# Tail of the GpSimd stream in the MoE phase: ordering of index staging, output-row waits and the last two scatters

A Trainium2 kernel in raw Bass, reviewed for correctness before it was run.

## The reference

~~~python
import math
import jax, jax.numpy as jnp
from jax import lax
import numpy as np
D_MODEL = 1024
BATCH = 1
SEQ = 1024
DEPTH = 2
N_META = 16
N_A_LAYERS = DEPTH // 2
N_B_LAYERS = DEPTH - N_A_LAYERS
SSM_GROUP = 16
SSM_GROUPS = D_MODEL // SSM_GROUP
SSM_STATE = 64
DT_MIN = 1e-3
DT_MAX = 1e-1
HEAD_DIM = 64
N_Q_HEADS = D_MODEL // HEAD_DIM
N_KV_HEADS = 4
GQA_GROUP = N_Q_HEADS // N_KV_HEADS
KV_DIM = N_KV_HEADS * HEAD_DIM
WINDOW = 128
BLOCK = 128
PAD_FRONT = BLOCK - N_META
NEG = -1e30
N_EXPERT_GROUPS = 4
EXPERTS_PER_GROUP = 8
N_EXPERTS = N_EXPERT_GROUPS * EXPERTS_PER_GROUP
TOP_K = 2
D_EXPERT = D_MODEL // 2
MOE_BLOCK = 128
RMS_EPS = 1e-6
kernel_name = 'yoco_s5_swa_sink_hier_moe'
F32 = jnp.float32
def rmsnorm(x, g):
    xf = x.astype(F32)
    y = xf * lax.rsqrt(jnp.mean(xf * xf, axis=-1, keepdims=True) + RMS_EPS)
    return (y * g.astype(F32)).astype(x.dtype)
def s5_mixer(u, a_re, a_im, log_dt, b_re, b_im, c_re, c_im, d_skip, w_glu):
    bsz, L, _ = u.shape
    uf = u.astype(F32)
    ug = uf.reshape(bsz, L, SSM_GROUPS, SSM_GROUP).astype(jnp.complex64)
    lam = lax.complex(a_re.astype(F32), a_im.astype(F32))
    dt = jnp.exp(log_dt.astype(F32))[:, None]
    a_bar = jnp.exp(lam * dt)
    b = lax.complex(b_re.astype(F32), b_im.astype(F32))
    b_bar = ((a_bar - 1.0) / lam)[:, :, None] * b
    bu = jnp.einsum('blgc,gpc->blgp', ug, b_bar)
    a_seq = jnp.broadcast_to(a_bar, bu.shape)
    def combine(e1, e2):
        a1, s1 = e1
        a2, s2 = e2
        return a2 * a1, a2 * s1 + s2
    _, states = lax.associative_scan(combine, (a_seq, bu), axis=1)
    c = lax.complex(c_re.astype(F32), c_im.astype(F32))
    y = jnp.einsum('blgp,gcp->blgc', states, c).real.reshape(bsz, L, D_MODEL)
    z = jax.nn.gelu(y + d_skip.astype(F32) * uf).astype(u.dtype)
    val, gate = jnp.split(z @ w_glu, 2, axis=-1)
    return val * jax.nn.sigmoid(gate)
def to_blocks(t):
    t = jnp.pad(t, ((0, 0), (PAD_FRONT, 0)) + ((0, 0),) * (t.ndim - 2))
    return t.reshape((t.shape[0], t.shape[1] // BLOCK, BLOCK) + t.shape[2:])
def band_keys(tb):
    prev = jnp.pad(tb, ((0, 0), (1, 0), (0, 0), (0, 0), (0, 0)))[:, :-1]
    return jnp.concatenate([prev, tb], axis=2)
def shared_kv(h, w_kv, b_kv):
    bsz, L, _ = h.shape
    k, v = jnp.split(h @ w_kv + b_kv, 2, axis=-1)
    k = k.reshape(bsz, L, N_KV_HEADS, HEAD_DIM)
    v = v.reshape(bsz, L, N_KV_HEADS, HEAD_DIM)
    k_band = band_keys(to_blocks(k))
    v_band = band_keys(to_blocks(v))
    return k_band, v_band, k[:, :N_META], v[:, :N_META]
def swa_sink_attention(h, w_q, b_q, sinks, w_o, b_o, k_band, v_band, k_meta, v_meta):
    bsz, L, _ = h.shape
    q = (h @ w_q + b_q).reshape(bsz, L, N_KV_HEADS, GQA_GROUP, HEAD_DIM)
    qb = to_blocks(q)
    nb = qb.shape[1]
    scale = HEAD_DIM ** -0.5
    s_band = jnp.einsum('bnqkgd,bnskd->bnkgqs', qb, k_band).astype(F32) * scale
    s_meta = jnp.einsum('bnqkgd,bmkd->bnkgqm', qb, k_meta).astype(F32) * scale
    qpos = jnp.arange(nb)[:, None] * BLOCK + jnp.arange(BLOCK)[None, :]
    kpos = jnp.arange(nb)[:, None] * BLOCK - BLOCK + jnp.arange(2 * BLOCK)[None, :]
    diff = qpos[:, :, None] - kpos[:, None, :]
    band_ok = (kpos[:, None, :] >= BLOCK) & (diff >= 0) & (diff < WINDOW)
    mpos = PAD_FRONT + jnp.arange(N_META)
    meta_ok = mpos[None, None, :] <= qpos[:, :, None]
    s_band = jnp.where(band_ok[None, :, None, None], s_band, NEG)
    s_meta = jnp.where(meta_ok[None, :, None, None], s_meta, NEG)
    sink = sinks.astype(F32).reshape(1, 1, N_KV_HEADS, GQA_GROUP, 1, 1)
    sink = jnp.broadcast_to(sink, s_meta.shape[:-1] + (1,))
    probs = jax.nn.softmax(jnp.concatenate([sink, s_meta, s_band], axis=-1), axis=-1)
    p_meta = probs[..., 1:1 + N_META].astype(v_band.dtype)
    p_band = probs[..., 1 + N_META:].astype(v_band.dtype)
    o = (jnp.einsum('bnkgqm,bmkd->bnqkgd', p_meta, v_meta)
         + jnp.einsum('bnkgqs,bnskd->bnqkgd', p_band, v_band))
    o = o.reshape(bsz, nb * BLOCK, D_MODEL)[:, PAD_FRONT:]
    return o @ w_o + b_o
def hier_moe(h, w_grp, b_grp, w_exp, b_exp, w_gate, w_up, w_down):
    bsz, L, D = h.shape
    t = h.reshape(-1, D)
    T = t.shape[0]
    grp_prob = jax.nn.softmax((t @ w_grp + b_grp).astype(F32), axis=-1)
    p_g, g_idx = lax.top_k(grp_prob, 1)
    exp_logits = (t @ w_exp + b_exp).astype(F32).reshape(T, N_EXPERT_GROUPS, EXPERTS_PER_GROUP)
    sel_idx = jnp.broadcast_to(g_idx[:, :, None], (T, 1, EXPERTS_PER_GROUP))
    sel_logits = jnp.take_along_axis(exp_logits, sel_idx, axis=1)[:, 0]
    q_top, e_local = lax.top_k(jax.nn.softmax(sel_logits, axis=-1), TOP_K)
    q_top = q_top / jnp.sum(q_top, axis=-1, keepdims=True)
    gates = p_g * q_top
    experts = g_idx * EXPERTS_PER_GROUP + e_local
    n_assign = T * TOP_K
    flat_e = experts.reshape(-1)
    flat_tok = jnp.repeat(jnp.arange(T), TOP_K)
    flat_gate = gates.reshape(-1)
    order = jnp.argsort(flat_e)
    se = flat_e[order]
    stok = flat_tok[order]
    sgate = flat_gate[order]
    counts = jnp.bincount(flat_e, length=N_EXPERTS)
    padded = (counts + MOE_BLOCK - 1) // MOE_BLOCK * MOE_BLOCK
    pad_end = jnp.cumsum(padded)
    pad_start = pad_end - padded
    start = jnp.cumsum(counts) - counts
    dest = pad_start[se] + jnp.arange(n_assign) - start[se]
    n_rows = (n_assign // MOE_BLOCK + 1 + N_EXPERTS) * MOE_BLOCK
    n_blk = n_rows // MOE_BLOCK
    row_tok = jnp.full((n_rows,), T, dtype=jnp.int32).at[dest].set(stok)
    t_pad = jnp.concatenate([t, jnp.zeros((1, D), t.dtype)], axis=0)
    xb = t_pad[row_tok].reshape(n_blk, MOE_BLOCK, D)
    blk_e = jnp.minimum(jnp.searchsorted(pad_end, jnp.arange(n_blk) * MOE_BLOCK, side='right'),
                        N_EXPERTS - 1)
    def run_block(args):
        xblk, e = args
        hid = jax.nn.silu(xblk @ w_gate[e]) * (xblk @ w_up[e])
        return hid @ w_down[e]
    yb = lax.map(run_block, (xb, blk_e)).reshape(n_rows, D)
    contrib = yb[dest] * sgate[:, None].astype(yb.dtype)
    out = jnp.zeros_like(t).at[stok].add(contrib)
    return out.reshape(bsz, L, D)
def setup_inputs(seed: int = 0) -> dict:
    key = jax.random.key(seed)
    ks = iter(jax.random.split(key, 40))
    nrm = lambda shape, s: jax.random.normal(next(ks), shape, F32) * s
    G, P, C = SSM_GROUPS, SSM_STATE, SSM_GROUP
    a_im0 = jnp.pi * jnp.arange(P, dtype=F32)
    return {
        'x': nrm((BATCH, SEQ, D_MODEL), 1.0),
        'meta_tokens': nrm((N_META, D_MODEL), 1.0),
        'norm_mix': 1.0 + nrm((DEPTH, D_MODEL), 0.02),
        'norm_ffn': 1.0 + nrm((DEPTH, D_MODEL), 0.02),
        'norm_kv': 1.0 + nrm((D_MODEL,), 0.02),
        'norm_final': 1.0 + nrm((D_MODEL,), 0.02),
        'ssm_a_re': -0.5 * jnp.exp(nrm((N_A_LAYERS, G, P), 0.05)),
        'ssm_a_im': a_im0 + nrm((N_A_LAYERS, G, P), 0.01),
        'ssm_log_dt': jax.random.uniform(next(ks), (N_A_LAYERS, G), F32,
                                         minval=math.log(DT_MIN), maxval=math.log(DT_MAX)),
        'ssm_b_re': nrm((N_A_LAYERS, G, P, C), (2 * C) ** -0.5),
        'ssm_b_im': nrm((N_A_LAYERS, G, P, C), (2 * C) ** -0.5),
        'ssm_c_re': nrm((N_A_LAYERS, G, C, P), P ** -0.5),
        'ssm_c_im': nrm((N_A_LAYERS, G, C, P), P ** -0.5),
        'ssm_d': nrm((N_A_LAYERS, D_MODEL), 1.0),
        'ssm_w_glu': nrm((N_A_LAYERS, D_MODEL, 2 * D_MODEL), D_MODEL ** -0.5),
        'w_kv': nrm((D_MODEL, 2 * KV_DIM), D_MODEL ** -0.5),
        'b_kv': nrm((2 * KV_DIM,), 0.01),
        'w_q': nrm((N_B_LAYERS, D_MODEL, D_MODEL), D_MODEL ** -0.5),
        'b_q': nrm((N_B_LAYERS, D_MODEL), 0.01),
        'attn_sinks': nrm((N_B_LAYERS, N_Q_HEADS), 1.0),
        'w_o': nrm((N_B_LAYERS, D_MODEL, D_MODEL), D_MODEL ** -0.5),
        'b_o': nrm((N_B_LAYERS, D_MODEL), 0.01),
        'moe_w_grp': nrm((DEPTH, D_MODEL, N_EXPERT_GROUPS), D_MODEL ** -0.5),
        'moe_b_grp': nrm((DEPTH, N_EXPERT_GROUPS), 0.01),
        'moe_w_exp': nrm((DEPTH, D_MODEL, N_EXPERTS), D_MODEL ** -0.5),
        'moe_b_exp': nrm((DEPTH, N_EXPERTS), 0.01),
        'moe_w_gate': nrm((DEPTH, N_EXPERTS, D_MODEL, D_EXPERT), D_MODEL ** -0.5),
        'moe_w_up': nrm((DEPTH, N_EXPERTS, D_MODEL, D_EXPERT), D_MODEL ** -0.5),
        'moe_w_down': nrm((DEPTH, N_EXPERTS, D_EXPERT, D_MODEL), D_EXPERT ** -0.5),
    }
def reference(x, meta_tokens, norm_mix, norm_ffn, norm_kv, norm_final,
              ssm_a_re, ssm_a_im, ssm_log_dt, ssm_b_re, ssm_b_im, ssm_c_re, ssm_c_im,
              ssm_d, ssm_w_glu, w_kv, b_kv, w_q, b_q, attn_sinks, w_o, b_o,
              moe_w_grp, moe_b_grp, moe_w_exp, moe_b_exp, moe_w_gate, moe_w_up, moe_w_down):
    bsz = x.shape[0]
    meta = jnp.broadcast_to(meta_tokens[None].astype(x.dtype), (bsz, N_META, D_MODEL))
    h = jnp.concatenate([meta, x], axis=1)
    shared = None
    for layer in range(DEPTH):
        if layer < N_A_LAYERS:
            i = layer
            h = h + s5_mixer(rmsnorm(h, norm_mix[layer]), ssm_a_re[i], ssm_a_im[i], ssm_log_dt[i],
                             ssm_b_re[i], ssm_b_im[i], ssm_c_re[i], ssm_c_im[i],
                             ssm_d[i], ssm_w_glu[i])
        else:
            if shared is None:
                shared = shared_kv(rmsnorm(h, norm_kv), w_kv, b_kv)
            j = layer - N_A_LAYERS
            k_band, v_band, k_meta, v_meta = shared
            h = h + swa_sink_attention(rmsnorm(h, norm_mix[layer]), w_q[j], b_q[j], attn_sinks[j],
                                       w_o[j], b_o[j], k_band, v_band, k_meta, v_meta)
        h = h + hier_moe(rmsnorm(h, norm_ffn[layer]), moe_w_grp[layer], moe_b_grp[layer],
                         moe_w_exp[layer], moe_b_exp[layer], moe_w_gate[layer],
                         moe_w_up[layer], moe_w_down[layer])
    h = rmsnorm(h, norm_final)
    return h[:, N_META:]
_drawn_inputs = setup_inputs
def setup_inputs(seed=0):
    import zlib
    import numpy as np
    out = dict(_drawn_inputs(seed))
    spreads = {}
    factors = {'norm_kv': 3.253,
     'norm_final': 7.325,
     'ssm_a_re': 39.04,
     'b_q': 6.917,
     'attn_sinks': 5.462,
     'b_kv': 6.367,
     'b_o': 5.643}
    for name, (base, spread) in spreads.items():
        noise = np.random.default_rng([zlib.crc32(name.encode()), seed]).standard_normal(out[name].shape)
        drawn = base * np.exp(spread * noise) if base else spread * noise
        out[name] = __import__('jax').numpy.asarray(drawn.astype(out[name].dtype))
    for name, factor in factors.items():
        out[name] = (out[name] * factor).astype(out[name].dtype)
    return out
~~~

## The kernel before

This version passed the check below.

Parts that the change does not touch are left out, as marked.

~~~python
import math
from contextlib import ExitStack
import numpy as np
import concourse.bass as bass
from concourse import mybir
F32 = mybir.dt.float32
F32R = mybir.dt.float32r
F16 = mybir.dt.float16
I32 = mybir.dt.int32
U32 = mybir.dt.uint32
ALU = mybir.AluOpType
ACT = mybir.ActivationFunctionType
AX = mybir.AxisListType
D = 1024
SEQ = 1024
N_META = 16
T_ALL = SEQ + N_META
P = 128
DC = D // P
XT = SEQ // P
EPS = 1e-6
G = 64
C = 16
S = 64
J = G // 2
L = 8
NCH = T_ALL // L
BLK = 13
NBLK = NCH // BLK
HW = (2 * L - 1) * C
LOG2E = 1.4426950408889634
LN2_A, LN2_B = 0.693359375, -2.12194440e-4
TWO_PI_A = 6.28125
TWO_PI_B = 2 * math.pi - TWO_PI_A
ROUND = 12582912.0
FACT = [1.0 / math.factorial(n) for n in range(8)]
W_KV = 4
N_YC = 4
RAW_AT = (229344 - 6 * 8192) // 256 * 256
TILE_ORDER = (0, XT) + tuple(range(1, XT))
# ... lines 41 to 49 left out
def semaphore_source(nc, ctx, prefix):
# ... lines 51 to 54 left out
    def sem(name):
        sems.append(nc.alloc_semaphore(name=prefix + name))
# ... lines 57 to 68 left out
def phase_mixer(nc, t):
    NT = XT + 1
    W = BLK - 1
    NH = G // 4
    HB = 4
    NU = J // 2
    NE = J // 4
    JC = J * C
    J8 = J // 4
    CB = DC
    NQ = 4
    QW = D // NQ
    BANKS = 6
    RW = G * NCH
    MR = 2 * N_META
# ... lines 84 to 86 left out
    with ExitStack() as ctx:
        def sb(name, shape, dt=F32):
            return ctx.enter_context(nc.sbuf_tensor("mix_" + name, shape, dt))
# ... lines 90 to 131 left out
        HALF = 4 * RW // 2
# ... lines 133 to 162 left out
        pst = ctx.enter_context(nc.psum_tensor("mix_pst", [P, 2, D], F32))
        psr = ctx.enter_context(nc.psum_tensor("mix_psr", [P, 4, 512], F32))
# ... lines 165 to 402 left out
        def _(dve):
# ... lines 404 to 408 left out
            V = nc.vector
# ... lines 410 to 432 left out
            R = [lam[:, q, :] for q in range(20)]
# ... lines 434 to 601 left out
        def _(pe):
            T = nc.tensor
# ... lines 604 to 766 left out
N_GRP = 4
E_GRP = 8
N_EXP = N_GRP * E_GRP
N_LG = N_GRP + N_EXP
F = D // 2
FC = F // P
RT = -(-T_ALL // P)
DH = 64
N_KV = 4
N_HEADS = D // DH
GQA = N_HEADS // N_KV
KV = N_KV * DH
NEG = -1e30
SC_W = N_META + 2 * P
K_META = tuple((3 * m + 1) * P + m * N_META for m in range(3))
K_W = XT * P + len(K_META) * N_META
# ... lines 783 to 789 left out
def projections(nc, t, sb, sem, ident, mhalf, ss, rstd, ps_x, acc):
    NT = XT + 1
    NC = W_KV + DC
# ... lines 793 to 818 left out
    HALVES = ((0, 512), (512, 512))
    REST = (XT * P, N_META)
# ... lines 821 to 851 left out
    def project_pool(pool):
        G_ = nc.gpsimd
# ... lines 854 to 869 left out
    def project_act(act):
        A = nc.scalar
# ... lines 872 to 901 left out
    def project_dve(dve):
        V = nc.vector
# ... lines 904 to 956 left out
    def project_pe(pe):
        T = nc.tensor
# ... lines 959 to 999 left out
def phase_moe(nc, t, layer, out=None):
    NT = XT + 1 if layer == 0 else XT
    last_layer = out is not None
    KC = DC // 2
    FW = FC // 2
    XTR = 2 * T_ALL // P
    TILES = N_EXP + XTR
    NO_ROW = 2047
    PACK = 2048
    ROWS = SEQ + (N_META if layer == 0 else 0)
    XB = 3
    NB = 6
# ... lines 1012 to 1016 left out
    with ExitStack() as ctx:
        def sb(name, shape, dt=F32):
            return ctx.enter_context(nc.sbuf_tensor(f"moe{layer}_{name}", shape, dt))
        def ps(name, banks):
            return ctx.enter_context(nc.psum_tensor(f"moe{layer}_{name}", [P, banks * 512], F32))
# ... lines 1022 to 1081 left out
        xg = sb("xg", [P, D])
        x_hi, x_lo = (sb(f"x_{x}", [P, DC, P], F32R) for x in ("hi", "lo"))
        silu = sb("silu", [P, F])
        hid = sb("hid", [P, F])
        lg_t = hid[0:N_LG, :].rearrange("n (b m) -> n b m", m=P)
        h_hi, h_lo = (sb(f"h_{x}", [P, FC, P], F32R) for x in ("hi", "lo"))
        y = sb("y", [P, D])
        ps_r = (ps_xt, ps_y)
        by_tile = ps_ht[:, 0:(NT + 1) * N_EXP].rearrange("p (e i) -> p i e", e=N_EXP)
        ps_lg = (ps_m, ps_g)
        lg = ps_u[:, 0:NT * N_LG].rearrange("p (i n) -> p i n", n=N_LG)
        ident_step, consts_set, rt_in, b_rt_in, gain_in, squares_done, pool_step, rstd_done, xn_done = (
            sem(x) for x in ("ident_step", "consts_set", "rt_in", "b_rt_in", "gain_in", "squares_done",
                             "pool_step", "rstd_done", "xn_done"))
        xn_out = [sem(f"xn_out{b}") for b in range(XB)]
        xt_mm_r, xt_cp_r, lg_mm, lg_biased, lg_done, exp_ready, exp_done, dve_step, mask_ready, zero_set, pfx_mm = (
            sem(x) for x in ("xt_mm_r", "xt_cp_r", "lg_mm", "lg_biased", "lg_done", "exp_ready", "exp_done",
                             "dve_step", "mask_ready", "zero_set", "pfx_mm"))
        iotas_set, tiles_done, oh_done, slot_mm, rows_ready, list_ready = (
            sem(x) for x in ("iotas_set", "tiles_done", "oh_done", "slot_mm", "rows_ready", "list_ready"))
        raw_in = [sem(f"raw_in{k}") for k in range(6)]
        hi_done, lo_done, w_used = (sem(x) for x in ("hi_done", "lo_done", "w_used"))
        x0_mm, x0_hi, x0_lo = (sem(x) for x in ("x0_mm", "x0_hi", "x0_lo"))
        ix_step, xg_in, xt_mm, xt_hi, xt_lo, silu_done, hid_done, ht_mm, ht_hi, ht_lo, y_done, y_out = (
            sem(x) for x in ("ix_step", "xg_in", "xt_mm", "xt_hi", "xt_lo", "silu_done", "hid_done",
                             "ht_mm", "ht_hi", "ht_lo", "y_done", "y_out"))
        if last_layer:
            yc_in = [sem(f"yc_in{b}") for b in range(NB)]
        last_mm, last_done = sem("last_mm"), sem("last_done")
        wkv_in, gained, wkv_hi, wkv_lo = (sem(x) for x in ("wkv_in", "gained", "wkv_hi", "wkv_lo"))
        y_free, h_new, fin_sq, fin_rstd, fin_done, out_done = (
            sem(x) for x in ("y_free", "h_new", "fin_sq", "fin_rstd", "fin_done", "out_done"))
        yc = raw[:, :, :].rearrange("p k (c d) -> p k c d", c=2)
        EARLY = (5, 6, 7)
        def first_pieces(k):
            return 2 + k
        slot_parts = [range(6 * b, min(6 * b + 6, 2 * NT)) for b in range(-(-2 * NT // 6))]
        def rows(i):
            return tile_rows(i)
        def lg_buffer(i):
            return i % 3 if i < XT else 3
        block = ctx.enter_context(nc.Block())
        @block.sync
        def _(sp):
            def load(k, expert):
                if k < 4:
                    src = (w_gate, w_up)[k // 2][expert][:, KC * (k % 2):KC * (k % 2 + 1), :]
                else:
                    src = w_down[expert][:, FW * (k - 4):FW * (k - 3), :]
                sp.dma_start(raw[:, k, :].rearrange("p (c f) -> p c f", c=KC if k < 4 else FW),
                             src).then_inc(raw_in[k], 16)
            sp.dma_start(w_rt[:, :, 0:N_GRP],
                         t["moe_w_grp"][layer].rearrange("(p c) n -> p c n", c=DC)).then_inc(rt_in, 16)
            sp.dma_start(w_rt[:, :, N_GRP:],
                         t["moe_w_exp"][layer].rearrange("(p c) n -> p c n", c=DC)).then_inc(rt_in, 16)
            sp.dma_start(b_rt[0:N_GRP, :], t["moe_b_grp"][layer].rearrange("(n o) -> n o", o=1),
                         allow_slow_non_contiguous=True).then_inc(b_rt_in, 16)
            sp.dma_start(b_rt[N_GRP:, :], t["moe_b_exp"][layer].rearrange("(n o) -> n o", o=1),
                         allow_slow_non_contiguous=True).then_inc(b_rt_in, 16)
            for i in range(NT):
                sp.wait_ge(xn_done, i + 1)
                sp.dma_start(xn_dram[i * P:i * P + rows(i), :], xn[0:rows(i), i % XB, :]).then_inc(xn_out[i % XB], 16)
                if i < NB:
                    load(i, 0)
            for k in range(4):
                sp.wait_ge(lo_done, first_pieces(k) + 1)
                load(k, 1)
            sp.wait_ge(list_ready, 2)
            n_q = sp.value_load(n_more[0:1, 0:1], min_val=0, max_val=XTR) + N_EXP
            def load_of(k, tile, number):
                expert = sp.value_load(tile_exp[0:1, bass.ds(tile, 1)], min_val=0, max_val=N_EXP - 1)
                for i, kk in enumerate(k):
                    sp.wait_ge(lo_done, number + (i - NB + 1))
                    sp.wait_ge(list_ready, 2)
                    src_e = bass.ds(expert, 1)
                    if kk < 4:
                        src = (w_gate, w_up)[kk // 2][src_e][:, :, KC * (kk % 2):KC * (kk % 2 + 1), :]
                    else:
                        src = w_down[src_e][:, :, FW * (kk - 4):FW * (kk - 3), :]
                    sp.dma_start(raw[:, kk, :].rearrange("p (c f) -> p c f", c=KC if kk < 4 else FW),
                                 src.rearrange("o p c f -> (o p) c f")).then_inc(raw_in[kk], 16)
            with sp.Fori(2, n_q) as e:
                load_of(range(4), e, e * 6)
                load_of(range(4, 6), e - 1, e * 6 + 4)
            last_expert = sp.value_load(tile_exp[0:1, bass.ds(n_q - 1, 1)], min_val=0, max_val=N_EXP - 1)
            for k in range(2):
                sp.wait_ge(lo_done, n_q * 6 + (k - 5))
                sp.wait_ge(list_ready, 2)
                sp.dma_start(raw[:, k, :].rearrange("p (c f) -> p c f", c=FW),
                             w_down[bass.ds(last_expert, 1)][:, :, FW * k:FW * (k + 1), :].rearrange(
                                 "o p c f -> (o p) c f")).then_inc(raw_in[k], 16)
            if last_layer:
                sp.dma_start(gain[:, :], t["norm_final"].partition_broadcast(P)).then_inc(gain_in, 16)
            else:
                sp.dma_start(g_kv[:, :], t["norm_kv"].rearrange("(p c) -> p c", c=DC)).then_inc(wkv_in, 16)
                sp.wait_ge(lo_done, n_q * 6 + (-2))
                for n in range(W_KV):
                    sp.dma_start(t["w_raw"][:, n], kv_columns(t, n)).then_inc(wkv_in, 16)
            sp.wait_ge(y_free, n_q + 1)
            if not last_layer:
                project_sp(sp)
            for i in range(NT if last_layer else 0):
                if i >= NB:
                    sp.wait_ge(h_new, 2 * (i - NB + 1))
                sp.dma_start(yc[0:rows(i), i % NB],
                             y_dram[2 * i * P:2 * (i * P + rows(i)), :].rearrange("(p k) d -> p k d", k=2)
                             ).then_inc(yc_in[i % NB], 16)
            if last_layer:
                for i in range(NT):
                    sp.wait_ge(fin_done, i + 1)
                    sp.dma_start(out[0, i * P:(i + 1) * P, :], h[:, i, :]).then_inc(out_done, 16)
                sp.wait_ge(out_done, 16 * NT)
            for b in range(XB):
                sp.wait_ge(xn_out[b], 16 * ((NT + XB - 1 - b) // XB))
        @block.gpsimd
        def _(pool):
            G_ = nc.gpsimd
            G_.memset(y[:, 0:1], 0.0).then_inc(y_free, 1)
            G_.memset(mhalf[:], -0.5).then_inc(consts_set, 1)
            make_identity(nc, pool, ident, ident_step)
            G_.memset(ones[:], 1.0).then_inc(consts_set, 1)
            pool.wait_ge(consts_set, 2)
            G_.affine_select(out=tri[:], in_=ones[:], compare_op=ALU.is_gt, fill=0.0, base=0,
                             pattern=[[1, P]], channel_multiplier=-1).then_inc(consts_set, 1)
            n_pool = [0]
            def link(ins):
                ins.then_inc(pool_step, 1)
                n_pool[0] += 1
                pool.wait_ge(pool_step, n_pool[0])
            def iota(dst, pattern, base, mult):
                n = int(np.prod([c for _, c in pattern]))
                link(G_.iota(iota_i[:, 0:n], pattern=pattern, base=base, channel_multiplier=mult))
                link(G_.tensor_copy(dst, iota_i[:, 0:n]))
            def constants(step):
                if step == 1:
                    iota(desc[:, :], [[-1, E_GRP]], E_GRP, 0)
                    iota(thr[:, :], [[P, RT - 1]], P, 0)
                elif step == 2:
                    iota(iota_m[:, :], [[1, P]], 0, 0)
                    iota(xbase0[:, :], [[-PACK, N_EXP]], PACK * (N_EXP - 1), 0)
                elif step == 3:
                    iota(iota_t[:, :], [[1, TILES]], 0, 0)
                    link(G_.memset(rst[:], 1.0))
                    link(G_.memset(rst[:, :, 0:1], 0.0))
                elif step == 4:
                    for k, sign in ((0, 1), (1, -1)):
                        iota(code[:, k, :], [[-sign * P, NT]], sign * NO_ROW, -sign)
                elif step == 5:
                    if NT > XT:
                        for k in range(2):
                            c = code[:, k, XT:NT]
                            link(G_.affine_select(out=c, in_=c, compare_op=ALU.is_gt, fill=0.0, base=N_META,
                                                  pattern=[[0, 1]], channel_multiplier=-1))
                    link(G_.iota(tile_exp[:, 0:N_EXP], pattern=[[1, N_EXP]], base=0, channel_multiplier=0))
                    link(G_.memset(ones_e[:], 1.0))
                    G_.memset(unit[:], 0.0).then_inc(iotas_set, 1)
            for i in range(NT):
                pool.wait_ge(squares_done, i + 1)
                s_i, r_i = ss[0:rows(i), i:i + 1], rstd[0:rows(i), i:i + 1]
                link(G_.tensor_scalar(s_i, s_i, 1.0 / D, EPS, ALU.mult, ALU.add))
                G_.tensor_tensor(r_i, s_i, mhalf[0:rows(i), :], ALU.pow).then_inc(rstd_done, 1)
                constants(i)
            for b in range(XB):
                pool.wait_ge(xn_out[b], 16 * ((NT + XB - 1 - b) // XB))
            pool.wait_ge(iotas_set, 1)
            def column(dst, idx, tile, step):
                pool.wait_ge(rows_ready, 1)
                G_.tensor_copy(dst[:, :], idx[:, bass.ds(tile, 1)]).then_inc(ix_step, 1)
                pool.wait_ge(ix_step, step)
                G_.tensor_tensor(unit[:, 0:1], mhalf[:, :], mhalf[:, :], ALU.mult)
            last_x, last_y = pool.to_reg(ROWS - 1), pool.to_reg(2 * ROWS - 1)
            def gather(index):
                G_.indirect_dma_start(xg[:, :], None, xn_dram[:, :],
                                      bass.IndirectOffsetOnAxis(index.bitcast(U32), 0),
                                      bounds_check=last_x, oob_is_err=False).then_inc(xg_in, 16)
            def send(index, rows_of_y):
                G_.indirect_dma_start(y_dram[:, :], bass.IndirectOffsetOnAxis(index.bitcast(U32), 0),
                                      rows_of_y, None, bounds_check=last_y, oob_is_err=False).then_inc(y_out, 16)
            def scatter(tile, step):
                column(si, idx_out, tile, step)
                send(si[:, :], y[:, :])
                pool.wait_ge(y_out, tile * 16 + 16)
                G_.tensor_tensor(unit[:, 1:2], mhalf[:, :], mhalf[:, :], ALU.mult).then_inc(y_free, 1)
            pool.wait_ge(rows_ready, 1)
            gather(idx_in[:, 0:1])
            pool.wait_ge(list_ready, 2)
            n_q = pool.value_load(n_more[0:1, 0:1], min_val=0, max_val=XTR) + N_EXP
            for tile in range(1, 3):
                pool.wait_ge(xt_mm, tile)
                column(gi, idx_in, tile, tile)
                gather(gi[:, :])
            with pool.Fori(1, n_q - 2) as e:
                pool.wait_ge(xt_mm, e + 2)
                column(gi, idx_in, e + 2, e * 2 + 1)
                gather(gi[:, :])
                pool.wait_ge(y_done, e)
                scatter(e - 1, e * 2 + 2)
            pool.wait_ge(y_done, n_q - 2)
            scatter(n_q - 3, n_q * 2 - 3)
            column(si_last, idx_out, n_q - 1, n_q * 2 - 2)
            column(si, idx_out, n_q - 2, n_q * 2 - 1)
            pool.wait_ge(y_done, n_q - 1)
            send(si[:, :], y[:, :])
            pool.wait_ge(last_done, 2)
            send(si_last[:, :], xg[:, :])
            pool.wait_ge(y_out, n_q * 16)
            G_.tensor_tensor(unit[:, 1:2], mhalf[:, :], mhalf[:, :], ALU.mult).then_inc(y_free, 2)
            if last_layer:
                for i in range(NT):
                    pool.wait_ge(fin_sq, i + 1)
                    s_i, r_i = ss[:, i:i + 1], rstd[:, i:i + 1]
                    link(G_.tensor_scalar(s_i, s_i, 1.0 / D, EPS, ALU.mult, ALU.add))
                    G_.tensor_tensor(r_i, s_i, mhalf[:, :], ALU.pow).then_inc(fin_rstd, 1)
            else:
                project_pool(pool)
        @block.scalar
        def _(act):
            A = nc.scalar
            def squares(i):
                if i:
                    act.wait_ge(squares_done, i)
                A.activation(xg[0:rows(i)], h[0:rows(i), i, :], ACT.Square,
                             accum_out=ss[0:rows(i), i:i + 1]).then_inc(squares_done, 1)
            squares(0)
            squares(1)
            for i in range(NT):
                if i + 2 < NT:
                    squares(i + 2)
                act.wait_ge(xt_mm_r, i + 1)
                if i >= 2:
                    act.wait_ge(lg_mm, i - 1)
                n = rows(i)
                A.copy(xt_r[:, i % 2, :, 0:n],
                       ps_r[i % 2].rearrange("p (c m) -> p c m", c=DC)[:, :, 0:n]).then_inc(xt_cp_r, 1)
                if i in EARLY:
                    k = EARLY.index(i)
                    act.wait_ge(raw_in[k], 16)
                    A.copy(hi[:, first_pieces(k) % 3, :], raw[:, k, :]).then_inc(hi_done, 3 if k == 0 else 1)
            act.wait_ge(exp_ready, 1)
            A.activation(eg[:, :, :], eg[:, :, :], ACT.Exp).then_inc(exp_done, 1)
            act.wait_ge(exp_ready, 2)
            A.activation(col["e2"][:, :], col["e2"][:, :], ACT.Exp).then_inc(exp_done, 1)
            act.wait_ge(list_ready, 2)
            n_q = act.value_load(n_more[0:1, 0:1], min_val=0, max_val=XTR) + N_EXP
            def split_hi(number, k, loads):
                act.wait_ge(raw_in[k], loads)
                act.wait_ge(w_used, number - 2)
                A.copy(hi[:, slot(number, k), :], raw[:, k, :]).then_inc(hi_done, 1)
            def slot(number, k):
                return number % 3 if isinstance(number, int) else k % 3
            def x_hi_part(e):
                act.wait_ge(xt_mm, e + 1)
                A.copy(x_hi[:, :, :].rearrange("p c m -> p (c m)"), ps_xt[:, :]).then_inc(xt_hi, 1)
            def silu_of(e):
                act.wait_ge(w_used, 4 if isinstance(e, int) and e == 0 else e * 6 + 2)
                A.activation(silu[:, :], ps_g[:, :], ACT.Silu).then_inc(silu_done, 1)
            def hidden_hi_part(e):
                act.wait_ge(ht_mm, e + 1)
                A.copy(h_hi[:, :, :].rearrange("p c m -> p (c m)"), ps_ht[:, :]).then_inc(ht_hi, 1)
            def last_y():
                for half in range(2):
                    act.wait_ge(last_mm, half + 1)
                    A.copy(xg[:, 512 * half:512 * half + 512], ps_y[:, 512 * half:512 * half + 512]).then_inc(last_done, 1)
            def store_y(e, used):
                act.wait_ge(w_used, used)
                act.wait_ge(y_free, e + 1)
                A.copy(y[:, :], ps_y[:, :]).then_inc(y_done, 1)
            def x_hi_halves(e):
                act.wait_ge(x0_mm, e + 1)
                A.copy(x_hi[:, 0:KC, :].rearrange("p c m -> p (c m)"), ps_xt[:, 0:512]).then_inc(x0_hi, 1)
                act.wait_ge(xt_mm, e + 1)
                A.copy(x_hi[:, KC:, :].rearrange("p c m -> p (c m)"), ps_xt[:, 512:]).then_inc(xt_hi, 1)
            x_hi_halves(0)
            split_hi(first_pieces(3), 3, 16)
            silu_of(0)
            for k in range(2):
                split_hi(6 + k, k, 32)
            act.wait_ge(w_used, 6)
            x_hi_halves(1)
            split_hi(8, 2, 32)
            hidden_hi_part(0)
            with act.Fori(1, n_q - 1) as e:
                split_hi(e * 6 + 3, 3, e * 16 + 16)
                split_hi(e * 6 + 4, 4, e * 16)
                act.wait_ge(hid_done, e)
                silu_of(e)
                split_hi(e * 6 + 5, 5, e * 16)
                x_hi_part(e + 1)
                for k in range(3):
                    split_hi(e * 6 + 6 + k, k, e * 16 + 32)
                hidden_hi_part(e)
                store_y(e - 1, e * 6 + 6)
            split_hi(n_q * 6 - 3, 3, n_q * 16)
            split_hi(n_q * 6 - 2, 4, n_q * 16 - 16)
            act.wait_ge(hid_done, n_q - 1)
            silu_of(n_q - 1)
            split_hi(n_q * 6 - 1, 5, n_q * 16 - 16)
            for k in range(2):
                act.wait_ge(raw_in[k], n_q * 16 + 16)
                act.wait_ge(w_used, n_q * 6 + k - 2)
                A.copy(hi[:, k, :], raw[:, k, :]).then_inc(hi_done, 1)
            hidden_hi_part(n_q - 1)
            store_y(n_q - 2, n_q * 6)
            for n in range(0 if last_layer else W_KV):
                if n == W_KV - 1:
                    last_y()
                act.wait_ge(gained, n + 1)
                A.copy(t["w_hi"][:, n], t["w_raw"][:, n]).then_inc(wkv_hi, 1)
            if last_layer:
                last_y()
            if last_layer:
                for i in range(NT):
                    act.wait_ge(h_new, 2 * (i + 1))
                    if i:
                        act.wait_ge(fin_sq, i)
                    A.activation(xg[:, :], h[:, i, :], ACT.Square, accum_out=ss[:, i:i + 1]).then_inc(fin_sq, 1)
            else:
                project_act(act)
        @block.vector
        def _(dve):
            V = nc.vector
            n_dve = [0]
            def link(ins):
                ins.then_inc(dve_step, 1)
                n_dve[0] += 1
                dve.wait_ge(dve_step, n_dve[0])
            V.memset(by_tile[:, 0, :], 0.0).then_inc(zero_set, 1)
            if NT > XT:
                link(V.memset(lg_t[:, lg_buffer(XT), :], 0.0))
            def logits(i):
                if i == 0:
                    dve.wait_ge(b_rt_in, 32)
                dve.wait_ge(lg_mm, i + 1)
                if 3 <= i < XT:
                    dve.wait_ge(lg_done, i - 2)
                V.tensor_scalar(lg_t[:, lg_buffer(i), 0:rows(i)], ps_lg[i % 2][0:N_LG, 0:rows(i)], b_rt[:, 0:1], None,
                                ALU.add).then_inc(lg_biased, 1)
            def first_lo(k):
                n = first_pieces(k)
                dve.wait_ge(hi_done, n + 1)
                V.tensor_tensor(lo[:, n % 3, :], raw[:, k, :], hi[:, n % 3, :].bitcast(F32),
                                ALU.subtract).then_inc(lo_done, 3 if k == 0 else 1)
            for i in range(NT):
                n = rows(i)
                dve.wait_ge(rstd_done, i + 1)
                if i >= XB:
                    dve.wait_ge(xt_mm_r, i - XB + 1)
                    dve.wait_ge(xn_out[i % XB], 16 * (i // XB))
                V.scalar_tensor_tensor(xn[0:n, i % XB, :], h[0:n, i, :], rstd[0:n, i:i + 1], gain[0:n, :],
                                       ALU.mult, ALU.mult).then_inc(xn_done, 1)
                if i >= 2:
                    logits(i - 2)
                if i - 1 in EARLY:
                    first_lo(EARLY.index(i - 1))
            if NT - 1 in EARLY:
                first_lo(EARLY.index(NT - 1))
            logits(NT - 2)
            logits(NT - 1)
            dve.wait_ge(lg_done, NT)
            dve.wait_ge(iotas_set, 1)
            def over_last(x, n):
                return x.unsqueeze(2).to_broadcast([P, NT, n])
            def over_tiles(x):
                return x.unsqueeze(2).to_broadcast([P, N_EXP, RT - 1])
            def first_max(values, n, top, weights, first, onehot):
                link(V.reduce_max(top, values, AX.X))
                link(V.tensor_tensor(weights, values, over_last(top, n), ALU.is_equal))
                link(V.tensor_tensor(weights, weights,
                                     desc[:, E_GRP - n:].unsqueeze(1).to_broadcast([P, NT, n]), ALU.mult))
                link(V.reduce_max(first, weights, AX.X))
                link(V.tensor_tensor(onehot, weights, over_last(first, n), ALU.is_equal))
            lg_g = lg[:, :, 0:N_GRP]
            first_max(lg_g, N_GRP, col["gmax"][:, :], w4[:, :, :], col["mwg"][:, :], ohg[:, :, :])
            V.tensor_tensor(eg[:, :, :], lg_g, over_last(col["gmax"][:, :], N_GRP), ALU.subtract).then_inc(exp_ready, 1)
            g_b = ohg[:, :, :].unsqueeze(3).to_broadcast([P, NT, N_GRP, E_GRP])
            by_group = wide[:, 0, :].rearrange("p (i g e) -> p i g e", g=N_GRP, e=E_GRP)
            link(V.tensor_tensor(by_group, lg[:, :, N_GRP:].rearrange("p i (g e) -> p i g e", g=N_GRP), g_b, ALU.mult))
            link(V.tensor_reduce(sel[:, :, :], by_group.rearrange("p i g e -> p i e g"), AX.X, ALU.add))
            first_max(sel[:, :, :], E_GRP, col["m1"][:, :], w8[:, :, :], mwe[:, 0, :], ohe[:, 0])
            link(V.scalar_tensor_tensor(sel[:, :, :], ohe[:, 0], -1e30, sel[:, :, :], ALU.mult, ALU.add))
            def mask(k):
                V.tensor_tensor(msk[:, k, :].rearrange("p (i g e) -> p i g e", g=N_GRP, e=E_GRP), g_b,
                                ohe[:, k].unsqueeze(2).to_broadcast([P, NT, N_GRP, E_GRP]),
                                ALU.mult).then_inc(mask_ready, 1)
            mask(0)
            first_max(sel[:, :, :], E_GRP, col["m2"][:, :], w8[:, :, :], mwe[:, 1, :], ohe[:, 1])
            mask(1)
            V.tensor_tensor(col["e2"][:, :], col["m2"][:, :], col["m1"][:, :], ALU.subtract).then_inc(exp_ready, 1)
            link(V.tensor_scalar(col["e0"][:, :], col["mwg"][:, :], -float(E_GRP), float(N_EXP + E_GRP), ALU.mult,
                                 ALU.add))
            link(V.tensor_tensor(expert[:, :, :], col["e0"][:, :].unsqueeze(1).to_broadcast([P, 2, NT]), mwe[:, :, :],
                                 ALU.subtract))
            dve.wait_ge(pfx_mm, 1)
            link(V.tensor_tensor_scan(cum[:, :, :].rearrange("p e i -> p (e i)"),
                                      rst[:, :, :].rearrange("p e i -> p (e i)"),
                                      ps_ht[:, 0:(NT + 1) * N_EXP], 0.0, ALU.mult, ALU.add))
            link(V.tensor_tensor(xe8[:, :, :], over_tiles(cum[:, :, NT]),
                                 thr[:, :].unsqueeze(1).to_broadcast([P, N_EXP, RT - 1]), ALU.is_gt))
            link(V.reduce_sum(xe[:, :], xe8[:, :, :], AX.X))
            link(V.tensor_tensor_scan(incl[:, :], ones_e[:, :], xe[:, :], 0.0, ALU.mult, ALU.add))
            V.tensor_tensor(pack[:, :, :], ps_m[:, 0:NT * N_EXP].rearrange("p (i e) -> p i e", e=N_EXP),
                            cum[:, :, 0:NT].rearrange("p e i -> p i e"), ALU.add)
# ... lines 1484 to 1610 left out
        def _(pe):
            T = nc.tensor
# ... lines 1613 to 1730 left out
            transpose_hidden(n_q - 1)
            pe.wait_ge(y_done, n_q - 1)
            pe.wait_ge(ht_lo, n_q)
            pe.wait_ge(lo_done, n_q * 6 + 2)
# ... lines 1735 to 1743 left out
def phase_attend(nc, t):
    H2 = 2
    HALF = D // 2
    SPLITS = {0: (0,), 1: (1,), 2: (2,), 3: (3,), 4: (4,), 5: (5,), 6: (6,), 7: (7,), 8: (8, 9), 9: (10,), 10: (11,),
              11: (12,), 12: (13,), 13: (14,), 14: (15,)}
    HEAD = 1 + P + N_META
    SECOND = HEAD + N_META
    ROW = SECOND + HEAD + P
    NS = XT * DC
    h, q_t, k_t, v_sb = t["h"], t["q_t"], t["k_t"], t["v_sb"]
    with ExitStack() as ctx:
        def sb(name, shape, dt=F32):
            return ctx.enter_context(nc.sbuf_tensor("att_" + name, shape, dt))
        def ps(name, shape):
            return ctx.enter_context(nc.psum_tensor("att_" + name, shape, F32))
# ... lines 1759 to 1823 left out
        def _(pool):
            nc.gpsimd.memset(v_meta[:], 0.0).then_inc(v_meta_zeros, 1)
            make_identity(nc, pool, ident, ident_step)
            G_ = nc.gpsimd
# ... lines 1828 to 1842 left out
        def _(act):
            A = nc.scalar
# ... lines 1845 to 1884 left out
        def _(dve):
            V = nc.vector
# ... lines 1887 to 1960 left out
        def _(pe):
            T = nc.tensor
# ... lines 1963 to 2038 left out
def program(nc, arrays):
    t = {name: nc.dram_tensor(name, a.shape, F32, kind="ExternalInput").ap() for name, a in arrays.items()}
    out = nc.dram_tensor("out", (1, SEQ, D), F32, kind="ExternalOutput").ap()
    for name, shape in (("xm_dram", [N_META, D]), ("h_dram", [C, G, HW]), ("zm_dram", [2 * G * C * L]),
                        ("xn_dram0", [T_ALL, D]), ("y_dram0", [2 * T_ALL, D]),
                        ("xn_dram1", [SEQ, D]), ("y_dram1", [2 * SEQ, D])):
        t[name] = nc.dram_tensor(name, shape, F32).ap()
    with ExitStack() as ctx:
        t["h_at"] = -(-nc.sbuf_base // 32) * 32
        t["h"] = ctx.enter_context(nc.sbuf_tensor("h", [P, XT + 1, D], F32))
        t["gain"] = ctx.enter_context(nc.sbuf_tensor("gain", [P, D], F32))
        phase_mixer(nc, t)
        t["gates"] = ctx.enter_context(nc.sbuf_tensor("gates", [P, 2, XT + 1], F32))
        lead(nc, lambda *a: ctx.enter_context(nc.sbuf_tensor(*a, F32)), 0)
# ... lines 2053 to 2061 left out
        with ExitStack() as att:
            att.enter_context(nc.sbuf_tensor("qkv", [P, (t["qkv_end"] - t["qkv_at"]) // 4], F32))
# ... lines 2064 to 2074 left out
~~~

## The change

After the steady loop, the GpSimd queue drains the last three expert tiles. It scatters tile `n_q - 3` as usual, stages the destination rows of the last two tiles in `si_last` and `si`, and sends tile `n_q - 2` from `y` and tile `n_q - 1` from `xg`. The edit takes the wait for the last `y` store ahead of the staging of `si`. The tail then has the same shape as `scatter` in the loop: wait for `y_done`, copy the index column, send.

~~~diff
--- before.py
+++ after.py
@@ -1278,10 +1278,10 @@
                 scatter(e - 1, e * 2 + 2)
             pool.wait_ge(y_done, n_q - 2)
             scatter(n_q - 3, n_q * 2 - 3)
             column(si_last, idx_out, n_q - 1, n_q * 2 - 2)
+            pool.wait_ge(y_done, n_q - 1)
             column(si, idx_out, n_q - 2, n_q * 2 - 1)
-            pool.wait_ge(y_done, n_q - 1)
             send(si[:, :], y[:, :])
             pool.wait_ge(last_done, 2)
             send(si_last[:, :], xg[:, :])
             pool.wait_ge(y_out, n_q * 16)
~~~

## The check

The check is the build for the chip, then a run in the instruction-level simulator with its race detector on. The run must end, and the outputs must be finite and agree with the reference within bounds. The ways it can end:

A. it passes
B. a data race: two accesses to the same memory (SBUF, PSUM or DRAM) that nothing orders, a PSUM bank conflict among them
C. a semaphore race: a wait that different increments can meet, or an increment or clear that is not ordered with a wait and can change what the wait sees
D. deadlock or hang: instructions wait on each other for ever, whether the build finds the cycle, the simulator stops, or the run times out
E. NaN or inf turns up in an output or on the way
F. wrong values: finite, but they differ from the reference by more than the check allows
G. a read of memory that was never written or still holds another tile's data, or an access out of bounds
H. the build refuses the kernel: no space, an operand or instruction that the hardware rules do not allow, or a check of the builder such as low-precision accumulation
I. the chip stops the program with an error

## The review, before the run

Only one wait moves. `pool.wait_ge(y_done, n_q - 1)` now stands before `column(si, idx_out, n_q - 2, n_q * 2 - 1)` instead of after it. The questions are whether the send is still ordered after its inputs, whether any count shifts, and whether Pool now blocks something that `y_done` needs.

**Deadlock, the first suspicion.** Pool now blocks on `y_done >= n_q - 1` before it makes its last `ix_step` increment.
- ACT reaches that count in `store_y(n_q - 2, n_q * 6)`. This needs `w_used >= n_q * 6` and `y_free >= n_q - 1`.
- `y_free` gets 1 from the opening memset and 1 from each scatter of tiles 0 to `n_q - 3`. That is `n_q - 1`, all made before the moved wait.
- `w_used` comes from the matmul stream, which needs gathered rows and weights. The last gather is `e + 2` with `e = n_q - 3`, tile `n_q - 1`, issued inside the loop.
- In the code shown, `ix_step` is waited on only by Pool inside `column`, and `si` is read only by Pool's own send. No other engine waits for the staging that is now delayed, and the old order blocked on the same count one column later.

**`ix_step` counts.** The first two columns take steps 1 and 2. The loop takes `2e + 1` and `2e + 2` up to `2*n_q - 4`. The tail scatter takes `2*n_q - 3`, `si_last` takes `2*n_q - 2`, and `si` takes `2*n_q - 1`. The order of the increments is unchanged, and Pool is the only engine making them.

**`y`, ACT write against DMA read.** `send(si[:, :], y[:, :])` follows the `y_done` wait in Pool's program order, now with a copy, an `ix_step` wait and a dummy multiply between. The wait still precedes the issue. No later write to `y` can intervene, because the last tile goes to `xg` through `last_y()`.

**`si`, Pool write against DMA read.** The previous read of `si` belongs to `scatter(n_q - 3, ...)`, which ends with `pool.wait_ge(y_out, tile * 16 + 16)`, a full completion. The new contents are ordered before the send by `pool.wait_ge(ix_step, step)` inside `column`. Without the old wait directly before the send, that `ix_step` wait still stands, as in `scatter`.

**`si_last` and `xg`.** `si_last` is staged before the moved wait, as before. `pool.wait_ge(last_done, 2)` still guards `xg`. The final `y_out` count is `n_q` sends times 16, matching `n_q * 16`.

**`y_done` meeting.** Only `store_y` on ACT increments it: `n_q - 2` times in the loop and once after, so `n_q - 1` is its exact final value. The wait is met by one increment in a single ordered stream.

**Build form.** A register-valued wait now stands before a copy with a register-held column offset, and the constant wait `pool.wait_ge(rows_ready, 1)` lies between. The line pair `pool.wait_ge(y_done, n_q - 2)` and `scatter(n_q - 3, ...)` already uses this form in the version that passed. The send without a wait directly before it also already occurs in `scatter`. No new register expression is introduced.

**Scratch, shapes and numerics.** The dummy writes to `unit[:, 0:1]` come from Pool alone. No index, operand, dtype or arithmetic changes, so the scattered bytes and rows are the same in both layers.

The place deserving the least trust is the final `send` from `y`, because its guard now sits several instructions earlier. Program order on one queue and the same arrangement in the loop close that suspicion. The remaining cost is a little latency, since the index copy no longer overlaps the wait for `y`.

Chances: A 96%, B 1%, C 1%, D 0.5%, E 0.2%, F 0.5%, G 0.2%, H 0.5%, I 0.1%.

Forecast: A

## The result

The version passed the check. It also gave the right result on a Trainium2 chip.

## An earlier try

An earlier version of this change failed with a data race:

~~~text
RaceCondition: Single-core race (core 0)
WRITE(moe0_unit) without proper synchronization with prior op WRITE(moe0_unit) which is Pool instruction #284, but this WRITE is only synchronized with Pool instructions through #283.
Prior Instruction I-4082 :  PL TensorTensor wait:S[moe0_ix_step]>=R[Pool_tmp_4079] out=[dt.float32@moe0_unit_set:[[2, 128], [1, 1]]] in=[dt.float32@moe0_mhalf_set:[[1, 128], [1, 1]], dt.float32@moe0_mhalf_set:[[1, 128], [1, 1]]] op=AluOpType.mult 
Current Instruction I-4084 :  PL TensorTensor wait:S[moe0_y_done]>=R[Pool_tmp_4063] out=[dt.float32@moe0_unit_set:[[2, 128], [1, 1]]] in=[dt.float32@moe0_mhalf_set:[[1, 128], [1, 1]], dt.float32@moe0_mhalf_set:[[1, 128], [1, 1]]] op=AluOpType.mult 
~~~

From that version to this one:

~~~diff
--- before.py
+++ after.py
@@ -1273,21 +1273,20 @@
             with pool.Fori(1, n_q - 2) as e:
                 pool.wait_ge(xt_mm, e + 2)
                 column(gi, idx_in, e + 2, e * 2 + 1)
                 gather(gi[:, :])
                 pool.wait_ge(y_done, e)
                 scatter(e - 1, e * 2 + 2)
             pool.wait_ge(y_done, n_q - 2)
             scatter(n_q - 3, n_q * 2 - 3)
             column(si_last, idx_out, n_q - 1, n_q * 2 - 2)
+            pool.wait_ge(y_done, n_q - 1)
             column(si, idx_out, n_q - 2, n_q * 2 - 1)
-            pool.wait_ge(y_done, n_q - 1)
-            G_.tensor_tensor(unit[:, 0:1], mhalf[:, :], mhalf[:, :], ALU.mult)
             send(si[:, :], y[:, :])
             pool.wait_ge(last_done, 2)
             send(si_last[:, :], xg[:, :])
             pool.wait_ge(y_out, n_q * 16)
             G_.tensor_tensor(unit[:, 1:2], mhalf[:, :], mhalf[:, :], ALU.mult).then_inc(y_free, 2)
             if last_layer:
                 for i in range(NT):
                     pool.wait_ge(fin_sq, i + 1)
                     s_i, r_i = ss[:, i:i + 1], rstd[:, i:i + 1]
~~~

## Why

**The scratch column `unit[:, 0:1]`.** The earlier try decides this place.
- That version had an extra `G_.tensor_tensor(unit[:, 0:1], mhalf[:, :], mhalf[:, :], ALU.mult)` after the `y_done` wait. It directly followed the dummy multiply that ends `column(si, ...)`.
- Both instructions write the same column. The first waits on `ix_step`, the second on `y_done`, as the tool text shows. The `y_done` count comes from ACT, and nothing shown makes ACT's store wait for that first multiply, so it says nothing about Pool's own previous write.
- The detector said the second write "is only synchronized with Pool instructions through #283", while the prior write was #284.

In the passing version every write to `unit[:, 0:1]` after the opening memset is the last line of a `column` call. Between two such writes there is always a `tensor_copy` with `.then_inc(ix_step, 1)` and then `pool.wait_ge(ix_step, step)`. The later multiply waits for a copy that stands after the earlier multiply. By the detector's "through #283" reckoning, such a wait covers Pool's own compute instructions up to that copy, the earlier multiply included.

The tail takes steps `2*n_q - 3`, `2*n_q - 2` and `2*n_q - 1`, each from its own copy, so the chain is unbroken.

Two things differ between the failing try and this version: the multiply is gone and the wait stands earlier. The version before the change has the wait in the late place, no extra multiply, and it passed. Removing the multiply is therefore enough. Whether the extra multiply would also race with the wait in its new place is not run.

**`y`, written by ACT and read by the send.** `pool.wait_ge(y_done, n_q - 1)` still stands ahead of `send(si[:, :], y[:, :])` in Pool's stream, now before `column(si, ...)`. The loop has the same form: `pool.wait_ge(y_done, e)`, then `scatter`, which calls `column` and `send`. ACT raises `y_done` `n_q - 2` times in its loop and once after it, so the wait asks for the final count. The last tile leaves through `xg`, so nothing overwrites `y` afterwards in the code shown. A wait placed below the send would leave the read unordered against `store_y`; not run.

**`si`, written by the copy and read by the send.** The `ix_step` wait inside `column` orders the copy before the send. The previous read of `si` ended under `pool.wait_ge(y_out, tile * 16 + 16)` in `scatter(n_q - 3, ...)`.

**No cycle.** In Pool's code order, `scatter(n_q - 3, ...)` comes first, then `column(si_last, ...)`, then the moved wait. ACT's `store_y(n_q - 2, n_q * 6)` waits for `y_free >= n_q - 1`. One memset and `n_q - 2` scatters supply that, all above the moved wait. Pool then waits for ACT, and in the code shown ACT, up to that store, waits for nothing that Pool does later. Had the wait stood above `scatter(n_q - 3, ...)`, `y_free` would stop at `n_q - 2` and the two would hold each other; not run.

**Not settled.** Most of the matmul stream is left out, so its part in raising `w_used` is known only from the run ending. No run shows whether the racing scratch writes could spoil a result: both store the same product, and no reader of that column appears in the lines shown. No timing is given for either order.

## On a chip

The version also gave the right result on a Trainium2 chip, which does not by itself show that other timings would agree. The Trainium skill's GPSIMD Engine Reference says consecutive Pool instructions are no barrier between Q7 cores and that waiting on a completion semaphore is what orders them. The order therefore rests on the `ix_step`, `y_done` and `y_out` waits in the code.

## The review in hindsight

The forecast was right. The deciding steps were the `y_free` count, which shows that `n_q - 1` is reached before the moved wait, and the comparison with the loop, where `wait_ge(y_done, e)` already stands before `column` and `send`.

One argument was weaker than it looked. The line "The dummy writes to `unit[:, 0:1]` come from Pool alone" closes the scratch column by naming a single writer. The earlier try failed with both writes coming from Pool alone. What makes the column safe is the `ix_step` copy and wait between every two dummy multiplies, visible in the body of `column`. The review had counted those steps and used their wait for `si`, but did not apply them to this write-after-write.

It named the final send from `y` as the place deserving the least trust. The one failure shown in this area was in the scratch column instead. The conclusion holds in both places.

## What to carry to other kernels

When a wait or a dummy instruction is moved or added on GpSimd, check scratch written only to carry a wait as carefully as real data: two writes to one column on the same engine were reported as a race here. Ask whether the second write stands behind an explicit drain of that engine, or waits on an increment made by the first or by a later compute instruction of that engine, or on one tied to it through another engine's wait; a DMA's or a nop's increment does not count by itself. Here a wait on another engine's semaphore, which nothing shown tied to the first write, did not count. When moving a wait earlier, recount what the other engine needs before it can raise that semaphore, and confirm that whatever part of it the waiting engine supplies stands above the new place.
